# A change to a kernel

A Trainium2 kernel in Tile. Each change is traced through the code before it is run; then its result is given, and at the end why.

## The inputs

From the reference program:

~~~python
D_MODEL = 1024
BATCH = 1
SEQ = 512
DEPTH = 2
HEAD_DIM = 64
CONV_CH = D_MODEL // 4
CONV_WIDTH = 31
ATT_WIDTH = 3 * D_MODEL // 8
N_ATT_HEADS = ATT_WIDTH // HEAD_DIM
DILATION_PAIRS = ((128, 1), (512, 4), (2048, 16))
ATT_BLOCK = 128
ALIBI_MAX_EXP = 8.0
MASK_VALUE = -1e30
REC_WIDTH = 3 * D_MODEL // 8
REC_KEY_DIM = 64
REC_VAL_DIM = 64
N_REC_HEADS = REC_WIDTH // REC_VAL_DIM
REC_KEY_WIDTH = N_REC_HEADS * REC_KEY_DIM
REC_CHUNK = 64
F_TINY = 1e-30
MIX_WIDTH = CONV_CH + ATT_WIDTH + REC_WIDTH
IN_SPLITS = (CONV_CH, CONV_CH, ATT_WIDTH, ATT_WIDTH, ATT_WIDTH,
             REC_KEY_WIDTH, REC_KEY_WIDTH, REC_KEY_WIDTH, REC_WIDTH, REC_WIDTH)
IN_COLS = sum(IN_SPLITS)
D_FF = ((8 * D_MODEL // 3 + 127) // 128) * 128
FFN_CONV_WIDTH = 3
N_MOD = 6
EPS = 1e-6
CHUNK = 64
Q_BLOCK = 128
ATT_HEADS = 8
ATT_HEAD_DIM = 64
IDX_HEADS = 8
IDX_DIM = 64
TOPK_MAX = 256
ROPE_THETA = 500000.0
ROPE_FRACTION_DIV = 4
GLA_HEADS = 4
GLA_DK = 128
GLA_DV = 256
GLA_TAU = 16.0
def setup_inputs(seed=0):
    out = dict(first_inputs(seed))
    for name, value in second_inputs(seed + 1).items():
        if name != "x":
            out[name + "_2"] = value
    return out
def setup_inputs(seed=0):
    import zlib
    import numpy as np
    out = dict(_drawn_inputs(seed))
    spreads = {}
    factors = {'norm1_w': 3.302,
     'conv_a_b': 8.0,
     'ln_a_w': 6.109,
     'ln_a_b': 8.0,
     'lb_gamma': 4.219,
     'rec_norm_w': 5.41,
     'gla_w_gate_2': 2.768,
     'gla_b_gate_2': 6.17,
     'gla_norm_g_2': 8.0,
     'b_mix_out_2': 2.726,
     'conv_b_2': 5.939,
     'norm2_w': 2.877}
    for name, (base, spread) in spreads.items():
        noise = np.random.default_rng([zlib.crc32(name.encode()), seed]).standard_normal(out[name].shape)
        drawn = base * np.exp(spread * noise) if base else spread * noise
        out[name] = __import__('jax').numpy.asarray(drawn.astype(out[name].dtype))
    for name, factor in factors.items():
        out[name] = (out[name] * factor).astype(out[name].dtype)
    return out
~~~

## The kernel

This version passes the check below. Parts that the changes do not touch are left out, as marked.

~~~python
import itertools
import math
from contextlib import ExitStack, contextmanager
import numpy as np
import concourse.bass as bass
import concourse.tile as tile
from concourse import mybir
F32 = mybir.dt.float32
F32R = mybir.dt.float32r
I32 = mybir.dt.int32
U8 = mybir.dt.uint8
AF = mybir.ActivationFunctionType
OP = mybir.AluOpType
PSUM = bass.MemoryType.PSUM
D = 1024
S = 512
# ... lines 17 to 19 left out
FF = 2816
NF = FF // 128
ALPHA = 4.0 ** 0.25
SLOPES = [float(np.float32(2.0 ** (-8.0 * i / 6))) for i in range(1, 7)]
OPEN = (4, 7, 8, 0, 2, 1, 3, 16)
FILL = (100, 115)
HEADS = 93
LAG = 2
# ... lines 28 to 34 stand in the diff
IQ, GQ, AQ, AK, GR, GB, GA = 1, 5, 9, 13, 17, 25, 33
FIRST_UP = (0, NF, 1)
MIX2 = (40, 16, 8, 40, 38, 40, 96)
BANKS = {"p": 4, "s": 2, "t": 1, "o": 1}
LNEXP = "natural_log_exp_and_others"
HALF = (slice(0, 256), slice(256, 512))
FULL = slice(0, 512)
def _cols(v):
    v = np.asarray(v)
    return np.ascontiguousarray(v.reshape(-1, 128).T)
def _pack_cm(w):
    K, C = w.shape
# ... lines 47 to 50 left out
VEC1 = (("b_ada", 48), ("norm1_w", 8), ("norm2_w", 8), ("conv_a_w", 62), ("conv_a_b", 2),
# ... lines 52 to 64 left out
def _constants():
# ... lines 66 to 75 left out
    c["sib"] = m
# ... lines 77 to 79 left out
    mult = (ad <= 64) * 1 + ((ad % 4 == 0) & (ad <= 256)) * 1 + ((ad % 16 == 0) & (ad <= 1024)) * 1
    t = np.zeros((6, 128, 896), np.float32)
    for h in range(6):
        with np.errstate(divide="ignore"):
            t[h] = np.where(mult > 0, -SLOPES[h] * ad + np.log(np.maximum(mult, 1)), NEG)
# ... lines 85 to 90 left out
def host_inputs(inp):
# ... lines 92 to 107 left out
    a["w1cm"] = np.stack([_pack_cm(cm[l]) for l in range(2)])
    a["w1open"] = a["w1cm"][0, OPEN, :, :].transpose(2, 1, 0, 3)
# ... lines 110 to 157 left out
    a.update(_constants())
# ... lines 159 to 173 left out
def part(g, n):
    yield from itertools.islice(g, n)
# ... lines 176 to 178 left out
def delay(g, n, cost):
    for _ in range(n):
        yield cost
    return (yield from g)
# ... lines 183 to 191 left out
def late(g, n, f):
    yield from itertools.islice(g, n)
    f()
    return (yield from g)
class Net:
    def __init__(self, tc, I, out, es):
        self.tc, self.nc, self.I, self.out = tc, tc.nc, I, out
        self.n = 0
        self.other = self.pinned = self.unpin = None
# ... lines 201 to 207 stand in the diff
        self.wp = pool("wts")
        self.hp = pool("hid")
        self.ps = pool("psum", space=PSUM)
        self.xd = es.enter_context(tc.tile_pool(name="xd", bufs=1, space=bass.MemoryType.DRAM))
        self.ident = self.one(self.cp, [128, 128], "ident")
        self.bones = self.one(self.cp, [128, 128], "bones")
        self.ones = self.one(self.cp, [128, 128], "ones")
        nc.vector.memset(self.ones, 1.0)
    def tile(self, pool, shape, tag, bufs, dt=F32):
        self.n += 1
        return pool.tile(shape, dt, name=f"{tag}_{self.n}", tag=tag, bufs=bufs)
    def one(self, pool, shape, name, dt=F32):
        return pool.tile(shape, dt, name=name, tag=name, bufs=1)
# ... lines 221 to 229 left out
    def bank(self, tag="p", shape=None):
        return self.tile(self.ps, shape or [128, S], tag, BANKS[tag])
    def load_x(self, src):
        self.xp = self.tc.alloc_tile_pool(name="x", bufs=1, side="right", reuse_waits="tile")
# ... lines 234 to 238 left out
    def store_x(self):
        self.n += 1
        d = self.xd.tile([128, NT, S], F32, name=f"xd{self.n}", tag="xd", bufs=1)
# ... lines 242 to 244 left out
    def split(self, H, L, src, eng=None):
        self.nc.scalar.copy(H, src)
        (eng or self.nc.vector).tensor_sub(L, src, H.bitcast(F32))
    def weights(self, src, pool=None):
        n, m = src.shape[1:]
        step = 512 // m
        out = []
        for i in range(0, n, step):
            c = min(step, n - i)
            raw = self.tile(self.wp, [128, step, m], "wraw", 4)
            self.nc.sync.dma_start(raw[:, :c], src[:, i:i + c])
            H = self.tile(pool or self.wp, [128, step, m], "wH", 4 if pool else 6, F32R)
            L = self.tile(pool or self.wp, [128, step, m], "wL", 4 if pool else 6, F32R)
# ... lines 258 to 266 left out
    def dense(self, src, xs, order=None):
        return drain(self.dense_steps(src, xs, order))
    def dense_tm(self, src, xs):
        return drain(self.dense_tm_steps(src, xs))
    def dense_steps(self, src, xs, order=None):
        order = order or range(len(xs))
        p = self.bank()
        K = len(xs)
        for k0 in range(0, K, 8):
            k1 = min(K, k0 + 8)
            w = self.weights(src[:, k0:k1])
            for i in range(k0, k1):
                k = order[i]
                self.mm3(p, w[k - k0], xs[k], i == 0, i == K - 1)
                self.tick()
                yield 0.65
        return p
    def tm_step(self, p, t, k, w, xs):
        x = xs[k]
        tk = slice(t * 128, t * 128 + 128)
        ins = self.mm3(p[t // 2][:, t % 2], (x[0][:, tk], x[1][:, tk]), w, k == 0 and t % 2 == 0, k == 7,
                       skip_group_check=True)
        if k == 0:
            if t % 2:
                self.after(ins, self.opened)
            self.opened = ins
    def dense_tm_steps(self, src, xs):
        p = [self.bank(shape=[128, 2, 256]) for _ in range(2)]
# ... lines 295 to 302 left out
    def turn(self, P, srcs, xs, order, norm, starts={}):
        K = len(xs)
        order = order or range(K)
# ... lines 306 to 309 left out
        for a, sl in enumerate(HALF):
            for i, (ct, w) in enumerate(zip(srcs, last)):
                p = self.bank(TURN[a][i], [128, 256])
                for n, k in enumerate(order):
                    self.mm3(p, w[k], (xs[k][0][:, sl], xs[k][1][:, sl]), n == 0, n == K - 1)
                    if a == 1 and i == 0 and n == 6:
                        norm.begin(0)
                        norm.emit(0, range(3))
                norm.take(ct, p, sl)
        norm.emit(0, range(3, 8))
        ps = [self.bank() for _ in starts]
        for a, sl in enumerate(HALF):
            for k in range(8):
                if a == 0 and k == TURN_AT:
                    norm.begin(1)
                    norm.emit(1, range(8))
                if starts:
                    x = norm.hs[k]
# ... lines 328 to 330 left out
    def after(self, ins, first):
        self.tc.add_manual_dep(getattr(ins, "ins", ins), getattr(first, "ins", first).name,
                               mybir.DependencyInfo(mybir.DependencyClass.NoSync, mybir.DependencyReason.DATA),
                               reason="bank opened")
    def behind(self, ins):
        if self.gate is not None:
            self.after(ins, self.gate)
# ... lines 338 to 346 left out
    def table(self, ins):
        self.other = ins
    def lnexp(self):
        self.pinned = self.nc.scalar.preload_act_table_set(LNEXP)
        if self.other is not None:
            self.after(self.pinned, self.other)
    def sigmoid(self, out, src, **kw):
        ins = self.nc.scalar.activation(out, src, AF.Sigmoid, **kw)
        if self.unpin is not None:
            self.after(ins, self.unpin)
            self.unpin = None
        self.table(ins)
    def act(self, out, src, func, **kw):
        ins = self.nc.scalar.activation(out, src, func, **kw)
        if self.pinned is not None:
            self.after(ins, self.pinned)
        self.unpin = ins
    def rsqrt(self, pool, tag, bufs, p, eps, scale, shape=None):
        r = self.tile(pool, shape or list(p.shape), tag, bufs)
        self.act(r, p, AF.Ln, bias=self.epst(eps)[:p.shape[0]], scale=scale)
        self.act(r, r, AF.Exp, scale=-0.5)
        return r
class RmsNorm:
    def __init__(self, N, P, update, w, sh):
        self.N, self.P, self.update, self.w, self.sh = N, P, update, w, sh
        self.acc = N.tile(P, [128, S], "y", 4)
        self.hs, self.r = [], None
    def take(self, k, p, sl):
        N, nc = self.N, self.N.nc
        self.update(k, p, sl)
        if k == 0:
            nc.scalar.square(self.acc[:, sl], N.x[k][:, sl])
        else:
            q = N.tile(self.P, [128, S], "y", 4)
            nc.scalar.square(q[:, sl], N.x[k][:, sl])
            nc.vector.tensor_add(self.acc[:, sl], self.acc[:, sl], q[:, sl])
    def begin(self, a):
        N = self.N
        p = N.bank("s", [128, 256])
        N.nc.tensor.matmul(p, N.ones, self.acc[:, HALF[a]], start=True, stop=True)
        self.r = N.rsqrt(self.P, "rs", 2, p, EPS, 1.0 / D)
    def emit(self, a, ks):
        N, nc, sl = self.N, self.N.nc, HALF[a]
        for k in ks:
            if a == 0:
                self.hs.append(N.hidden())
            H, L = (t[:, sl] for t in self.hs[k])
            x, w = N.x[k][:, sl], self.w[:, k:k + 1]
            if self.sh is None:
                nc.vector.scalar_tensor_tensor(x, x, w, self.r, op0=OP.mult, op1=OP.mult)
                N.split(H, L, x)
            else:
                sh = self.sh[:, k:k + 1]
                t = N.tile(self.P, [128, S], "y", 4)[:, :256]
                nc.vector.scalar_tensor_tensor(t, x, w, self.r, op0=OP.mult, op1=OP.mult)
                nc.scalar.activation(H, t, AF.Identity, bias=sh)
                nc.vector.scalar_tensor_tensor(L, t, sh, H.bitcast(F32), op0=OP.add, op1=OP.subtract)
def silu_c(N, P, pool):
    nc = N.nc
    c = N.one(pool, [128, D], "c")
    row = N.one(P, [1, D], "crow")
    s = N.one(P, [1, D], "csig")
    nc.sync.dma_start(row, N.I["c"])
    N.sigmoid(s, row)
    nc.vector.tensor_mul(row, row, s)
    for i in range(2):
        p = N.bank("o")
# ... lines 414 to 420 stand in the diff
        w = N.tile(pool, [128, D], "ada", bufs)
        nc.sync.dma_start(w, N.I["w_ada"][l, j])
# ... lines 423 to 429 stand in the diff
    o = OFF1[name][0]
    w = N.one(N.cp, [128, 8], f"gw{which}")
    nc.vector.scalar_tensor_tensor(w, mod[:, sc:sc + 8], 1.0, vec[:, o:o + 8], op0=OP.add, op1=OP.mult)
    return w, mod[:, sh:sh + 8]
def conv_pad(N, P, pv, pg):
    nc = N.nc
    g = N.tile(P, [128, S], "tmp", N.ntmp)
    N.sigmoid(g, pg)
    pad = N.tile(P, [128, S + 30], "pad", 2)
    nc.gpsimd.memset(pad[:, :15], 0.0)
    nc.gpsimd.memset(pad[:, S + 15:], 0.0)
    nc.vector.tensor_mul(pad[:, 15:S + 15], pv, g)
    return pad
# ... lines 443 to 456 stand in the diff
    p = N.bank("s")
    for i in range(2):
        nc.tensor.matmul(p, N.ones, ys[i], start=i == 0, stop=i == 1)
    sq = []
    for i in range(2):
        nc.vector.scalar_tensor_tensor(ys[i], p, -1.0 / 256, ys[i], op0=OP.mult, op1=OP.add)
        q = N.tile(P, [128, S], "tmp", N.ntmp)
        nc.scalar.square(q, ys[i])
        sq.append(q)
    yield 2
    p = N.bank("s")
    for i in range(2):
        nc.tensor.matmul(p, N.ones, sq[i], start=i == 0, stop=i == 1)
    r = N.rsqrt(P, "tmp", N.ntmp, p, EPS, 1.0 / 256)
    w0, b0 = OFF1["ln_a_w"][0], OFF1["ln_a_b"][0]
    for i in range(2):
        nc.vector.tensor_mul(ys[i], ys[i], r)
        nc.vector.tensor_scalar(ys[i], ys[i], vec[:, w0 + i:w0 + i + 1], vec[:, b0 + i:b0 + i + 1],
                                op0=OP.mult, op1=OP.add)
def conv_silu(N, P, ys):
    for i in range(2):
        g = N.tile(P, [128, S], "tmp", N.ntmp)
        N.sigmoid(g, ys[i])
        N.nc.vector.tensor_mul(ys[i], ys[i], g)
def values(N, P, ps, vt, g):
    v = N.tile(P, [128, 4, 256], "V", N.nv)
    for t in range(4):
        N.nc.scalar.copy(v[:, t], ps[t])
    vt[g] = v
def head_values(N, P, vt, h):
# ... lines 487 to 490 left out
    nc.scalar.copy(v[:, :, :64], src)
    nc.gpsimd.tensor_sub(v[:, :, 64:], src, v[:, :, :64].bitcast(F32))
    return v
def weighted_values(N, P, v, SH, SL, dst, n=4):
    nc = N.nc
    o = N.bank("o", [128, 256])
# ... lines 497 to 500 left out
    nc.scalar.copy(lo, o[64:128])
# ... lines 502 to 506 left out
class Recurrence:
    def __init__(self, N, P, vec, l, sib):
        self.N, self.P, self.vec = N, P, vec
        self.sib = sib
        nc = N.nc
        o = OFF1["lb_gamma"][0]
        g0, g1 = vec[:, o:o + 6], vec[:, o + 6:o + 12]
        self.lb = self.oml = None
        if l == 1:
            lb = N.one(P, [128, 6], "lb")
            oml = N.one(P, [128, 6], "oml")
            m = N.one(P, [128, 6], "lbm")
            e0 = N.one(P, [128, 6], "lbe0")
            nc.vector.tensor_max(m, g0, g1)
            nc.vector.tensor_sub(e0, g0, m)
            nc.vector.tensor_sub(lb, g1, m)
            N.act(e0, e0, AF.Exp)
            N.act(lb, lb, AF.Exp)
            nc.vector.tensor_add(e0, e0, lb)
            nc.vector.reciprocal(e0, e0)
            nc.vector.tensor_mul(lb, lb, e0)
            nc.vector.tensor_scalar(oml, lb, -1.0, 1.0, op0=OP.mult, op1=OP.add)
            self.lb, self.oml = lb, oml
        self.q, self.fk, self.done = {}, {}, set()
    def queries(self, p, j):
        N, P, nc = self.N, self.P, self.N.nc
# ... lines 533 to 537 left out
    def gates(self, p, j, i):
        N, P, nc = self.N, self.P, self.N.nc
        if i == 0:
            self.fk[j] = N.tile(P, [128, 2, S], "rF", 2), N.tile(P, [128, 2, S], "rK", 2)
        F, K = self.fk[j]
        f, k = F[:, i], K[:, 1 - i]
        N.sigmoid(f, p)
        N.sigmoid(k, p, scale=-1.0)
        if self.lb is not None:
            c = slice(2 * j + i, 2 * j + i + 1)
            nc.vector.tensor_scalar(f, f, self.oml[:, c], self.lb[:, c], op0=OP.mult, op1=OP.add)
            nc.vector.tensor_scalar(k, k, self.oml[:, c], None, op0=OP.mult)
        if i == 1:
            nc.vector.tensor_scalar(F, F, 1e-30, None, op0=OP.max)
            self.done.add(j)
    def products(self, K, Q, blocks):
        N = self.N
        ps, at = [N.bank("s") for _ in range(2)], 0
        for ks, qs in blocks:
            w = qs.stop - qs.start
            for p, r in zip(ps, (slice(0, 64), slice(64, 128))):
# ... lines 559 to 561 left out
    def start(self, j):
        N, P, nc = self.N, self.P, self.N.nc
        q, (F, K) = self.q.pop(j), self.fk.pop(j)
        s = N.tile(P, [128, S], "tmp", N.ntmp)
        nc.vector.tensor_add(s, K[:, 0], K[:, 1])
        Q = N.tile(P, [128, 2, S], "rW", 2)
        nc.vector.tensor_mul(Q, F, q[:, None, :].to_broadcast([128, 2, S]))
        T = [F]
# ... lines 570 to 574 left out
        blk = [slice(128 * i, 128 * i + 128) for i in range(4)]
        ps = self.products(s, q, [(b, b) for b in blk])
        acc = N.tile(P, [128, 2, 4, 128], "rW", 2)
        for e in range(2):
            nc.scalar.copy(acc[:, e], ps[e].rearrange("p (b t) -> p b t", b=4))
        return Q, K, T, acc
    def operands(self, n, Q, K):
        N, m = self.N, S // (2 * n)
        view = lambda t, d: pattern(t, 0, (d, 2), (2 * n, m), (1, n))
        out = []
        for t in (K, Q):
            x = N.tile(self.P, [128, S], "rS", 5)
            N.nc.scalar.copy(view(x, n), view(t, S + n))
# ... lines 588 to 594 left out
    def level(self, lev, Q, K, T, acc):
        nc, n = self.N.nc, LEVELS[lev]
        f, b = slice(0, 64), slice(64, 128)
        ops = self.operands(n, Q, K)
        self.grow(n, Q, K, T[lev])
        yield 1
        blk = [slice(128 * i, 128 * i + 128) for i in range(4)]
        ps = self.products(*ops, [(x, x) for x in blk])
# ... lines 603 to 609 stand in the diff
    def cross(self, Q, K, T, acc):
        N, P = self.N, self.P
        blk = [slice(128 * i, 128 * i + 128) for i in range(4)]
        ops = self.operands(128, Q, K)
        self.grow(128, Q, K, T[7])
        yield None
        cr = self.products(*ops, [(blk[i], blk[i ^ 1]) for i in range(4)])
        ops = self.operands(256, Q, K)
        W = []
        def near(h):
            W.append([weight_tiles(N, P) for _ in range(2)])
            for e, (SH, SL) in enumerate(W[h]):
                for c in range(2):
                    i = 2 * h + c
                    N.split(SH[:, i, blk[c]], SL[:, i, blk[c]], acc[:, e, i])
                    N.split(SH[:, i, blk[1 - c]], SL[:, i, blk[1 - c]], cr[e][:, blk[i]])
        near(0)
        for h in range(2):
# ... lines 628 to 630 left out
            far = self.products(*ops, [(blk[k0 + i], slice(256 * h, 256 * h + 256)) for i in range(2)])
# ... lines 632 to 634 left out
    def pair(self, j, vt, o):
        N, P = self.N, self.P
        yield from ready_when(lambda: j in self.done, 1)
        x = self.start(j)
        yield 1
        for lev in range(len(LEVELS)):
            yield from self.level(lev, *x)
            yield 1
        yield from ready_when(lambda: j // 2 in vt, 1)
        v = [head_values(N, P, vt, 2 * j + e) for e in range(2)]
        a = 0
        for W in self.cross(*x):
            yield 1
            if W is None:
# ... lines 649 to 653 left out
    def finish(self, o, pg, mixed):
        N, P, nc = self.N, self.P, self.N.nc
# ... lines 656 to 658 left out
        p = N.bank("s")
        nc.tensor.matmul(p, N.bones, sq, start=True, stop=True)
# ... lines 661 to 664 left out
def q_part(N, P, q, odd, scale):
    nc = N.nc
    r = slice(64, 128) if odd else slice(0, 64)
    o = slice(0, 64) if odd else slice(64, 128)
    qs = N.tile(P, [128, S], *N.qtag, F32R)
    N.behind(nc.scalar.activation(qs[r], q[r], AF.Copy, scale=scale))
    nc.vector.scalar_tensor_tensor(qs[o], q[r], scale, qs[r].bitcast(F32), op0=OP.mult, op1=OP.subtract)
    return qs, r
def low_keys(N, P):
    N.kz = [N.one(P, [128, S], f"kz{e}", F32R) for e in range(2)]
    for e, t in enumerate(N.kz):
        N.nc.gpsimd.memset(t[64 - 64 * e:128 - 64 * e].bitcast(F32), 0.0)
def qk_parts(N, P, q, k, odd, scale):
    nc = N.nc
    qs, r = q_part(N, P, q, odd, scale)
    o = slice(0, 64) if odd else slice(64, 128)
    ks = N.tile(P, [128, S], *N.ktag, F32R)
    N.behind(nc.scalar.copy(ks[r], k[r]))
    N.behind(nc.scalar.copy(ks[o], k[r]))
# ... lines 684 to 686 left out
def softmax_rows(N, P, p, bias, w):
# ... lines 688 to 690 left out
    nc.vector.tensor_tensor_reduce(s, p[:, :w], bias, -1.0, 3e38, op0=OP.add, op1=OP.min, accum_out=st[:, 0:1])
    N.act(s, s, AF.Exp, scale=-1.0, bias=st[:, 0:1], accum_out=st[:, 1:2])
    nc.vector.reciprocal(st[:, 2:3], st[:, 1:2])
    nc.vector.tensor_scalar(s, s, st[:, 2:3], None, op0=OP.mult)
    return s
def transpose_probs(N, s, nk, qt, SH, SL):
    nc = N.nc
    p = N.bank("t", [128, 4, 128])
    for kt in range(nk):
        nc.tensor.transpose(p[:, kt], s[:, 128 * kt:128 * kt + 128], N.ident)
    o = slice(128 * (qt % 2), 128 * (qt % 2) + 128)
    N.split(SH[:, :nk, o], SL[:, :nk, o], p[:, :nk])
def attention_head(N, P, q, k, vt, h, out, bias, e, causal):
# ... lines 704 to 707 left out
    for a in range(2):
# ... lines 709 to 713 left out
        for t in (2 * a, 2 * a + 1):
            tk = slice(128 * t, 128 * t + 128)
            n = t + 1 if causal else 4
            w, wm = 128 * n, max(256, 128 * n)
            p = N.bank("s")
            nc.tensor.matmul(p[:, :wm], qh[:, tk], kh[:, :wm], start=True, stop=False)
            nc.tensor.matmul(p[:, :wm], qh[:, tk], kl[:, :wm], start=False, stop=True)
            s = softmax_rows(N, P, p, bias(t), w)
# ... lines 722 to 731 left out
def opening(N, P, c, mod, vec):
    nc, I = N.nc, N.I
    acc = N.tile(P, [128, S], "acc", 1)
    nc.scalar.square(acc, N.x[0])
    N.lnexp()
    for k in range(1, NT):
        q = N.tile(P, [128, S], "sq", 3)
        nc.scalar.square(q, N.x[k])
        nc.vector.tensor_add(acc, acc, q)
    p = N.bank("s")
# ... lines 742 to 757 stand in the diff
        nc.scalar.activation(h[0], t, AF.Identity, bias=sh)
        nc.vector.scalar_tensor_tensor(h[1], t, sh, h[0].bitcast(F32), op0=OP.add, op1=OP.subtract)
        hs.append(h)
        for i, p in enumerate(ps):
            N.mm3(p, W[i], h, k == 0, k == 7)
    return hs, dict(zip(OPEN, ps))
def block1_layer(N, l, mod, vec, sib, src, step, hs, ready):
    nc, I = N.nc, N.I
# ... lines 766 to 773 stand in the diff
        vt, pads, qk = {}, [], {}
        orec = [N.tile(P, [128, S], "orec", 3) for _ in range(3)]
        oatt = [N.tile(P, [128, S], "oatt", 3) for _ in range(3)]
        def gates(j):
            yield from cm(4 + j, lambda p: rec.queries(p, j))
            for i in range(2):
                yield from cm(7 + 2 * j + i, lambda p: rec.gates(p, j, i))
        def vals(g):
            ps = yield from N.dense_tm_steps(I["w1tm"][l, g], hs)
            values(N, P, ps, vt, g)
        def conv_in():
            for i in range(2):
                pv = []
                yield from cm(i, pv.append)
                yield from cm(2 + i, lambda p: pads.append(conv_pad(N, P, pv[0], p)))
        def gate_out():
            for j in range(3):
                def take(p):
                    g = N.tile(P, [128, S], "sg", 3)
                    N.sigmoid(g, p)
                    o = OFF1["rec_norm_w"][0] + j
                    nc.vector.scalar_tensor_tensor(g, p, vec[:, o:o + 1], g, op0=OP.mult, op1=OP.mult)
                    sg.append(g)
                yield from cm(13 + j, take)
        def qk_in(j):
            ts = []
            for base in (16, 19):
                def take(p):
                    t = N.tile(P, [128, S], "qk", 4)
                    nc.scalar.copy(t, p)
                    ts.append(t)
                yield from cm(base + j, take)
            qk[j] = ts
        sg, ys, done = [], [None, None], set()
        mixed, first = [], {}
        order = (5, 6, 7, 0, 1, 2, 3, 4)
        chain = itertools.chain
        def heads(e):
            if e == 0:
                for j in range(3):
                    yield from rec.pair(j, vt, orec[j])
                N.lnexp()
                done.add("rec")
            yield from ready_when(lambda: "rec" in done, 1)
            for j in range(3):
                yield from ready_when(lambda: j in qk and (2 * j + e + 6) // 4 in vt, 1)
                yield from dilated_head(N, P, 2 * j + e, *qk[j], vt, oatt[j][64 * e:64 * e + 64])
                done.add((j, e))
        def conv():
            for i in range(2):
                yield from ready_when(lambda: len(pads) > i, 1)
                yield from conv_taps(N, P, vec, pads, ys, i)
            N.lnexp()
            yield from conv_norm(N, P, vec, ys)
            conv_silu(N, P, ys)
        def finish():
            mixed.extend(N.hidden() for _ in range(8))
            yield 0
            yield from ready_when(lambda: len(sg) == 3, 0.5)
            for i in range(3):
                yield from rec.finish(orec[i], sg[i], mixed[5 + i])
                yield 1
            for i in range(2):
                N.split(*mixed[i], ys[i])
            for j in range(2):
                yield from ready_when(lambda: {(j, 0), (j, 1)} <= done, 0.5)
                N.split(*mixed[2 + j], oatt[j])
        def out(ct):
            first[ct] = yield from N.dense_steps(I["w1out"][l, ct], mixed, order)
        drain(chain(gates(0), vals(0)))
        early = [out(ct) for ct in range(3)]
        fill = chain(conv_in(), gates(1), gates(2), vals(1), gate_out(), qk_in(0), vals(2), qk_in(1), qk_in(2),
# ... lines 846 to 852 stand in the diff
        nc.vector.scalar_tensor_tensor(x, p, mod[:, 16 + ct:17 + ct], x, op0=OP.mult, op1=OP.add)
    with N.tc.tile_pool(name="turn", bufs=1, reuse_waits="tile") as P:
        N.lnexp()
        norm = RmsNorm(N, P, update, *gated(N, mod, vec, 2, "norm2_w"))
        for ct in range(6):
            if ct < 3:
                drain(early[ct])
            norm.take(ct, first.pop(ct) if ct < 3 else N.dense(I["w1out"][l, ct], mixed, order), FULL)
        ready = N.turn(P, {ct: I["w1out"][l, ct] for ct in (6, 7)}, mixed, order, norm,
                       {i: I["w1up"][l, i] for i in FIRST_UP})
    return norm.hs, ready
def block1_ffn(N, l, mod, vec, step, hs, ready, norm, starts):
    nc, I = N.nc, N.I
    def update(ct, p, sl):
        x = N.x[ct][:, sl]
        nc.vector.scalar_tensor_tensor(x, p, mod[:, 40 + ct:41 + ct], x, op0=OP.mult, op1=OP.add)
    return ffn(N, hs, ready, I["w1up"][l], I["w1dn"][l], vec[:, OFF1["conv_f_w"][0]:OFF1["conv_f_w"][1]],
               (-1, 0, 1), AF.Gelu, None, lambda P: RmsNorm(N, P, update, *norm()), starts, step)
def block1(N, I2):
    nc, I = N.nc, N.I
    with N.tc.tile_pool(name="b1", bufs=1) as B:
        vecs = [N.one(B, [128, NV1], f"vec1_{l}") for l in range(2)]
        mods = [N.one(B, [128, 48], f"mod{l}") for l in range(2)]
        sib = N.one(B, [128, 7, 128], "sib", U8)
        fn = N.one(B, [128, 8], "fnorm")
        freq = N.one(B, [128, 1], "freq")
        with N.tc.tile_pool(name="open", bufs=1, reuse_waits="tile") as P:
            c = silu_c(N, P, B)
            nc.sync.dma_start(vecs[0], I["vec1"][0])
            N.load_x(lambda k: I["x"][:, k])
            hs, ready = opening(N, P, c, mods[0], vecs[0])
            t = N.one(P, [128, 7, 128], "sibf")
            nc.sync.dma_start(t, I["sib"])
            nc.vector.tensor_copy(sib, t)
            nc.sync.dma_start(vecs[1], I["vec1"][1])
            nc.sync.dma_start(fn, I["fnorm"])
            nc.sync.dma_start(N.ident, I["ident"])
            nc.sync.dma_start(N.bones, I["bones"])
            nc.sync.dma_start(freq, I["freq"])
        def steps(g):
            def step(n):
                for _ in range(n):
                    if next(g, 0) is not None:
                        break
            return step
# ... lines 898 to 905 stand in the diff
            hs, ready = block1_layer(N, l, mods[l], vecs[l], sib, src, step, hs, ready)
            if l == 0:
                hs, ready = block1_ffn(N, l, mods[l], vecs[l], step, hs, ready,
                                       lambda: gated(N, mods[1], vecs[1], 1, "norm1_w"),
                                       {i: I["w1cm"][1, i] for i in (4, 7, 8)})
                src = N.store_x()
            else:
                return block1_ffn(N, l, mods[l], vecs[l], step, hs, ready, lambda: (fn, None), I2)
def ffn(N, hs, ready, up, dn, taps, shifts, act, bias, norm, starts, step):
    nc = N.nc
    with N.tc.tile_pool(name="ffn", bufs=1, reuse_waits="tile") as P:
        a = []
        for j in range(NF):
            ys = []
            for s in range(2):
                ct = j + NF * s
                p = ready.pop(ct) if ct in ready else N.dense(up[ct], hs)
                step(1)
                y = N.tile(P, [128, S], "y", 4)
                c = taps[:, 3 * ct:3 * ct + 3]
                mid = shifts.index(0)
                if bias is None:
                    nc.scalar.activation(y, p, AF.Copy, scale=c[:, mid:mid + 1])
                else:
                    nc.scalar.activation(y, p, AF.Identity, scale=c[:, mid:mid + 1], bias=bias[:, ct:ct + 1])
                for i, d in enumerate(shifts):
                    if d < 0:
                        nc.vector.scalar_tensor_tensor(y[:, -d:], p[:, :S + d], c[:, i:i + 1], y[:, -d:],
                                                       op0=OP.mult, op1=OP.add)
                    elif d > 0:
                        nc.vector.scalar_tensor_tensor(y[:, :S - d], p[:, d:], c[:, i:i + 1], y[:, :S - d],
                                                       op0=OP.mult, op1=OP.add)
                ys.append(y)
            N.table(nc.scalar.activation(ys[0], ys[0], act))
            nc.vector.tensor_mul(ys[0], ys[0], ys[1])
            H = N.tile(P, [128, S], "aH", NF, F32R)
            L = N.tile(P, [128, S], "aL", NF, F32R)
            N.split(H, L, ys[0], nc.gpsimd)
            a.append((H, L))
# ... lines 945 to 951 stand in the diff
MAGIC = 12582912.0
def rope_tables(N, tab, tmp, f):
    nc = N.nc
    cs, sn, ang, k = tab[:, :S], tab[:, S:], tmp[:, :S], tmp[:, S:]
    pi = k.bitcast(I32)
    nc.sync.dma_start(pi, N.I["pos"].to_broadcast([128, S]))
    yield
    nc.vector.tensor_copy(ang, pi)
    nc.vector.tensor_scalar(ang, ang, f, None, op0=OP.mult)
    yield
    nc.vector.tensor_scalar(k, ang, 1.0 / TWO_PI, MAGIC, op0=OP.mult, op1=OP.add)
# ... lines 963 to 967 left out
    for c in (c1, c2, c3):
        nc.vector.scalar_tensor_tensor(ang, k, -c, ang, op0=OP.mult, op1=OP.add)
# ... lines 970 to 972 left out
    nc.vector.tensor_scalar(ang, sn, math.pi / 2, None, op0=OP.add)
    yield
    nc.vector.tensor_scalar(k, ang, top, None, op0=OP.is_gt)
    nc.vector.scalar_tensor_tensor(ang, k, -TWO_PI, ang, op0=OP.mult, op1=OP.add)
    nc.vector.tensor_scalar(cs, ang, -top, top, op0=OP.max, op1=OP.min)
    yield
    ins = nc.scalar.activation(tab, tab, AF.Sin)
    N.after(ins, N.other)
    N.table(ins)
    N.tabs = N.xd.tile([128, 2, S], F32, name="tabs", tag="tabs", bufs=1)
    nc.sync.dma_start(N.tabs.rearrange("p a b -> p (a b)"), tab)
class Rope:
    def __init__(self, N, P, tab):
        self.N = N
        self.cs, self.sn = tab[:, 0], tab[:, 1]
        self.ys = [N.one(P, [128, S], f"swap{i}") for i in range(3)]
        for y in self.ys:
            N.nc.gpsimd.memset(y, 0.0)
        self.n = 0
    def begin(self, x):
        y = self.ys[self.n % len(self.ys)]
# ... lines 994 to 998 left out
    def end(self, x, y):
        N, nc = self.N, self.N.nc
        for ins in (nc.vector.tensor_mul(x, x, self.cs), nc.vector.tensor_mul(y, y, self.sn)):
            N.after(ins, N.product)
        nc.vector.tensor_add(x, x, y)
def rotated(N, P, src, hs, rope, out, ready=None):
    for j in range(4):
        p = ready.pop(0) if ready else (yield from N.dense_steps(src[j], hs))
        x = N.tile(P, [128, S], "X", 8)
        N.nc.scalar.copy(x, p)
# ... lines 1009 to 1013 left out
def index_parts(N, P, p, rope):
    nc = N.nc
    mc = N.tile(P, [128, S], "tmp", N.ntmp)
    nc.scalar.copy(mc, p)
# ... lines 1018 to 1022 left out
    p = N.bank("t", [128, 4, 32])
# ... lines 1024 to 1026 left out
    nc.vector.tensor_scalar(w8, p[:, :, :8], 8.0 ** -0.5, None, op0=OP.mult)
    end = rope.begin(mc)
    kH = N.tile(P, [128, S], *N.ktag, F32R)
    def keys():
        end()
        for kl, r in zip(N.kz, (slice(0, 64), slice(64, 128))):
            nc.scalar.copy(kH[r], mc[:64])
            nc.vector.tensor_sub(kl[r], mc[:64], kH[:64].bitcast(F32))
    return glr, w8, kH, keys
def stacked(N, out, src, low):
    nc = N.nc
    for i, l in enumerate((0,) + low):
# ... lines 1039 to 1041 left out
        else:
            nc.scalar.copy(o, src)
def index_scores(N, P, iq, w8, kH, sc):
    nc = N.nc
    for h in range(8):
        yield from ready_when(lambda: len(iq) > h // 2, 1)
        qs, _ = q_part(N, P, iq[h // 2], h % 2, 0.125)
        for t in range(1, 4):
            w = 128 * (t + 1)
            tk = slice(128 * t, 128 * t + 128)
            p = N.bank("s")
# ... lines 1053 to 1056 left out
            if h == 0:
                nc.vector.tensor_scalar(sc[t][:, :w], y[:, :w], w8[:, t, 0:1], None, op0=OP.mult)
            else:
                nc.vector.scalar_tensor_tensor(sc[t][:, :w], y[:, :w], w8[:, t, h:h + 1], sc[t][:, :w],
                                               op0=OP.mult, op1=OP.add)
# ... lines 1062 to 1065 left out
def top_keys(N, P, sc):
    nc = N.nc
    for t in range(1, 4):
# ... lines 1069 to 1075 left out
        nc.vector.tensor_scalar(s, s, -1.5e30, NEG, op0=OP.is_gt, op1=OP.mult)
def sparse_attention(N, P, aq, ak, vt, bias, outs):
    def heads(e):
        for j in range(4):
            if j not in out:
                out[j] = N.tile(P, [128, S], "tmp", N.ntmp)
            yield from attention_head(N, P, aq[j], ak[j], vt, 2 * j + e, out[j][64 * e:64 * e + 64],
                                      lambda t: bias[t][:, :128 * t + 128], e, True)
            done.add((j, e))
# ... lines 1085 to 1089 left out
class Gla:
    def __init__(self, N, P, l, tri, chunks, vec):
        self.N, self.P, self.l, self.tri, self.chunks, self.vec = N, P, l, tri, chunks, vec
        self.kd, self.q, self.vt, self.o, self.outs = [], [], [], [], []
    def decays(self, glr):
        N, P, nc = self.N, self.P, self.N.nc
# ... lines 1096 to 1102 left out
        for t in range(4):
            p = N.bank("o")
# ... lines 1105 to 1107 left out
            N.act(y, y, AF.Exp, scale=-1.0)
            N.act(y, y, AF.Ln, bias=N.epst(1.0))
# ... lines 1110 to 1113 left out
        total = N.bank("t", [8, S])
        for t in range(4):
            H, L = (N.tile(P, [128, S], "tmp", N.ntmp, F32R) for _ in range(2))
            N.split(H, L, la[t])
            p = N.bank("o")
# ... lines 1119 to 1123 left out
            N.act(y, p, AF.Exp, scale=1.0 / 16)
# ... lines 1125 to 1127 left out
        N.act(e, total, AF.Exp, scale=1.0 / 16)
        yield 1
        p = N.bank("t", [128, 4, 8])
# ... lines 1131 to 1133 left out
        nc.scalar.copy(self.et, p)
    def keys(self, hs):
        for g in range(2):
            ps = yield from self.N.dense_tm_steps(self.N.I["w2tm"][self.l, g], hs)
# ... lines 1138 to 1140 left out
    def queries(self, hs):
        N = self.N
        for h in range(4):
            p = yield from N.dense_steps(N.I["w2cm"][self.l, GQ + h], hs)
            y = N.tile(self.P, [128, S], "G", 16)
            N.nc.scalar.activation(y, p, AF.Copy, scale=128.0 ** -0.5)
            self.q.append(y)
    def values(self, hs):
        N, P, nc = self.N, self.P, self.N.nc
        for h in range(4):
            ps = yield from N.dense_tm_steps(N.I["w2tm"][self.l, 2 + h], hs)
# ... lines 1152 to 1155 left out
            nc.vector.tensor_scalar(m, m, 1.0 / 256, None, op0=OP.mult)
            nc.gpsimd.tensor_sub(v, v, m[:, :, None].to_broadcast([128, 4, 256]))
            self.vt.append(v)
    def scan(self):
        N, P, nc = self.N, self.P, self.N.nc
# ... lines 1161 to 1163 left out
        for c in range(8):
            t, r = c // 2, slice(64 * (c % 2), 64 * (c % 2) + 64)
            new = [N.tile(P, [128, 2, 256], "st", 4) for _ in range(2)]
            for h in range(4):
                p = N.bank("s", [128, 256])
                mm(p, self.kd[t][r, 128 * h:128 * h + 128], self.vt[h][r, t], start=True, stop=True)
                s = new[h // 2][:, h % 2]
                if c == 0:
                    nc.scalar.copy(s, p)
                else:
                    nc.vector.scalar_tensor_tensor(s, st[h // 2][:, h % 2], self.et[:, h, c:c + 1], p,
                                                   op0=OP.mult, op1=OP.add)
# ... lines 1176 to 1186 left out
        N, nc = self.N, self.N.nc
# ... lines 1188 to 1192 left out
        N.gate = nc.scalar.copy(self.o[h][:, :, tk], self.bank[:, h])
    def norm(self, a, h):
        N, P, nc = self.N, self.P, self.N.nc
        o = self.o[h][:, :, HALF[a]]
        sq = N.tile(P, [128, 2, 256], "tmp", N.ntmp)
        nc.scalar.square(sq, o)
        nc.vector.tensor_add(sq[:, 0], sq[:, 0], sq[:, 1])
        p = N.bank("s", [128, 256])
        nc.tensor.matmul(p, N.ones, sq[:, 0], start=True, stop=True)
        r = N.rsqrt(P, "lo", 2, p, LN_EPS, 1.0 / 256)
        nc.gpsimd.tensor_mul(o, o, r[:, None, :].to_broadcast([128, 2, 256]))
    def gated(self, hs):
        N, P, nc = self.N, self.P, self.N.nc
        N.soon(3, lambda: [self.norm(1, h) for h in range(2)])
        N.soon(6, lambda: [self.norm(1, h) for h in range(2, 4)])
        for k in range(8):
            p = yield from N.dense_steps(N.I["w2cm"][self.l, GR + k], hs)
            g = N.tile(P, [128, S], "tmp", N.ntmp)
            N.sigmoid(g, p)
            gn = self.vec[:, OFF2["gla_norm_g"][0] + k:OFF2["gla_norm_g"][0] + k + 1]
            nc.vector.scalar_tensor_tensor(g, p, gn, g, op0=OP.mult, op1=OP.mult)
            nc.vector.tensor_mul(g, g, self.o[k // 2][:, k % 2])
            H = N.tile(P, [128, S], "G", 16, F32R)
            L = N.tile(P, [128, S], "G", 16, F32R)
            N.split(H, L, g, nc.gpsimd)
            self.outs.append((H, L))
class DeepNorm:
    def __init__(self, N, P, bias, g, b, out=None):
        self.N, self.P, self.bias, self.g, self.b, self.out = N, P, bias, g, b, out
        self.hs = []
        if bias is not None:
            for k in range(NT):
                N.nc.scalar.activation(N.x[k], N.x[k], AF.Identity, scale=ALPHA, bias=bias[:, k:k + 1])
        self.c, self.a1, self.a2 = (N.tile(P, [128, S], "y", 4) for _ in range(3))
    def take(self, k, p, sl):
        N, P, nc = self.N, self.P, self.N.nc
        x, c, a1, a2 = N.x[k][:, sl], self.c[:, sl], self.a1[:, sl], self.a2[:, sl]
        if k == 0:
            scale = ALPHA if self.bias is None else 1.0
            nc.vector.scalar_tensor_tensor(x, x, scale, p, op0=OP.mult, op1=OP.add)
            pc = N.bank("s")
            nc.tensor.matmul(pc, N.ones, x, start=True, stop=True)
            nc.scalar.mul(c, pc, 1.0 / 128)
            nc.vector.tensor_sub(x, x, c)
            for j in range(1, NT):
                nc.vector.scalar_tensor_tensor(N.x[j], N.x[j], scale, c, op0=OP.mult, op1=OP.subtract)
            nc.scalar.square(a2, x)
            nc.gpsimd.tensor_copy(a1, x)
        else:
            nc.vector.tensor_add(x, x, p)
            q = N.tile(P, [128, S], "y", 4)[:, sl]
            nc.scalar.square(q, x)
            nc.gpsimd.tensor_add(a1, a1, x)
            nc.vector.tensor_add(a2, a2, q)
    def begin(self, a):
        N, P, nc = self.N, self.P, self.N.nc
        p = [N.bank("s", [128, 256]) for _ in range(2)]
        for t, acc in zip(p, (self.a1, self.a2)):
# ... lines 1251 to 1256 left out
        N.act(r, r, AF.Ln, bias=N.epst(LN_EPS))
        N.act(r, r, AF.Exp, scale=-0.5)
    def emit(self, a, ks):
        N, nc, sl = self.N, self.N.nc, HALF[a]
# ... lines 1261 to 1273 left out
def block2(N, hs, ready, out):
    nc, I = N.nc, N.I
    N.ntmp, N.vbufs, N.nv = 4, 2, 4
    N.qtag, N.ktag = ("qs", 2), ("ks", 2)
    with N.tc.tile_pool(name="b2", bufs=1) as B:
        tri = N.one(B, [128, 128], "tri", F32R)
        with N.tc.tile_pool(name="tri", bufs=1) as P:
# ... lines 1281 to 1292 left out
        for l in range(2):
            vec = N.tile(B, [128, NV2], "vec2", 1)
            nc.sync.dma_start(vec, I["vec2"][l])
            V = lambda n: vec[:, OFF2[n][0]:OFF2[n][1]]
            src = N.store_x()
            N.drop_x()
            with N.tc.tile_pool(name="mix2", bufs=1, reuse_waits="tile") as P:
                chain = itertools.chain
# ... lines 1301 to 1333 left out
                drain(chain(gla.gated(hs), att_values(), gates_b()))
# ... lines 1335 to 1351 left out
            with N.tc.tile_pool(name="turn", bufs=1, reuse_waits="tile") as Q:
                N.lnexp()
                norm = DeepNorm(N, Q, V("b_mix_out"), V("ln1_g"), V("ln1_b"))
                for ct in range(6):
                    norm.take(ct, N.dense(I["w2out"][l, ct], mixed), FULL)
                ready = N.turn(Q, {ct: I["w2out"][l, ct] for ct in (6, 7)}, mixed, None, norm,
                               {i: I["w2up"][l, i] for i in FIRST_UP})
            hs, ready = ffn(N, norm.hs, ready, I["w2up"][l], I["w2dn"][l], V("conv_w"), (-2, -1, 0),
# ... lines 1360 to 1364 left out
def build(tc, I, out):
    with ExitStack() as es:
        N = Net(tc, I, out, es)
        hs, ready = block1(N, second_starts(I, 0))
        block2(N, hs, ready, out)
        N.drop_x()
def kernel(**inputs):
# ... lines 1372 to 1374 left out
    arrays, I = {}, {}
    for name, a in host_inputs(inputs).items():
        arrays["in_" + name] = a
        I[name] = nc.dram_tensor("in_" + name, a.shape, mybir.dt.from_np(a.dtype), kind="ExternalInput").ap()
# ... lines 1379 to 1384 left out
~~~

## The check

Each version is built for the chip and then run in the instruction-level simulator with its race detector on. The run must end, and the outputs must be finite and agree with the reference within bounds. A version can fail by a data race, a semaphore race, a deadlock, NaN or inf, wrong values, a read of memory that it has not written, or a refusal by the build. The simulator fills memory that was never written with NaN and refuses most reads of bytes that still belong to an earlier tile. Tile gives a tile its slot at its first write; tiles of one tag take their slots in the order in which the code first writes them, while other ready work may be reordered; a deadlock over slots is found when the kernel is built.

## Change 1, to the kernel above

~~~diff
--- before.py
+++ after.py
@@ -28,7 +28,7 @@
 OPEN_TAGS = "ppppssto"
 TURN = ("ot", "pp")
 TURN_AT = 3
-CONV = (0, 210)
+CONV = (0, 150)
 LEVELS = (1, 2, 4, 8, 16, 32, 64)
 NEG = -1e30
 ROPE_LAG = 10
@@ -201,7 +201,7 @@
         self.ntmp, self.vbufs, self.nv = 4, 2, 3
         self.qtag = self.ktag = ("rS", 5)
         self.pending = []
-        self.gate = None
+        self.gate = self.level = None
         nc = self.nc
         pool = lambda name, **k: es.enter_context(tc.tile_pool(name=name, bufs=1, **k))
         self.cp = pool("const")
@@ -414,7 +414,7 @@
         nc.tensor.matmul(p, N.ones[0:1], row[:, S * i:S * i + S], start=True, stop=True)
         nc.scalar.copy(c[:, S * i:S * i + S], p)
     return c
-def ada(N, l, c, mod, vec, order, pool, bufs):
+def ada(N, l, c, mod, order, pool, bufs, vec=None):
     nc = N.nc
     for j in order:
         yield
@@ -423,7 +423,9 @@
         ins = nc.vector.scalar_tensor_tensor(w, w, 1.0, c, op0=OP.mult, op1=OP.mult, accum_out=mod[:, j:j + 1])
         if bufs == 1:
             N.after(ins, N.product)
-        nc.vector.tensor_add(mod[:, j:j + 1], mod[:, j:j + 1], vec[:, j:j + 1])
+    if vec is not None:
+        cols = slice(order[0], order[-1] + 1)
+        nc.vector.tensor_add(mod[:, cols], mod[:, cols], vec[:, cols])
 def gated(N, mod, vec, which, name):
     nc = N.nc
     sh, sc = (0, 8) if which == 1 else (24, 32)
@@ -443,14 +445,17 @@
 def conv_taps(N, P, vec, pads, ys, i):
     nc = N.nc
     pad = pads[i]
-    y = N.tile(P, [128, S], "cv", 2)
+    y = N.bank("t")
     w0, b0 = OFF1["conv_a_w"][0] + 31 * i, OFF1["conv_a_b"][0] + i
     nc.scalar.activation(y, pad[:, :S], AF.Identity, scale=vec[:, w0:w0 + 1], bias=vec[:, b0:b0 + 1])
     for j in range(1, 31):
         yield 1
         w = vec[:, w0 + j:w0 + j + 1]
-        nc.vector.scalar_tensor_tensor(y, pad[:, j:j + S], w, y, op0=OP.mult, op1=OP.add)
-    ys[i] = y
+        ins = nc.vector.scalar_tensor_tensor(y, pad[:, j:j + S], w, y, op0=OP.mult, op1=OP.add)
+        if N.level is not None:
+            N.after(ins, N.level)
+    ys[i] = N.tile(P, [128, S], "cv", 2)
+    nc.scalar.copy(ys[i], y)
 def conv_norm(N, P, vec, ys):
     nc = N.nc
     yield 1
@@ -603,7 +608,8 @@
         for e in range(2):
             p = ps[e].rearrange("p (b t) -> p b t", b=4)
             if n < 64:
-                nc.vector.copy_predicated(acc[:, e], self.sib[:, lev, None, :].to_broadcast([128, 4, 128]), p)
+                self.N.level = nc.vector.copy_predicated(
+                    acc[:, e], self.sib[:, lev, None, :].to_broadcast([128, 4, 128]), p)
             else:
                 nc.scalar.copy(acc[f, e, :, 64:], p[f, :, 64:])
                 nc.scalar.copy(acc[b, e, :, :64], p[b, :, :64])
@@ -742,16 +748,19 @@
     nc.tensor.matmul(p, N.ones, acc, start=True, stop=True)
     r = N.rsqrt(P, "rs", 1, p, EPS, 1.0 / D)
     ps = [N.bank(t) for t in OPEN_TAGS]
-    steps = ada(N, 0, c, mod, vec, [j for k in range(8) for j in (k, 8 + k)], P, 6)
+    steps = ada(N, 0, c, mod, [j for k in range(8) for j in (k, 8 + k)], P, 6)
     next(steps)
     o = OFF1["norm1_w"][0]
+    wb = N.tile(P, [128, 8], "wb", 1)
+    nc.vector.scalar_tensor_tensor(wb, vec[:, 8:16], 1.0, vec[:, o:o + 8], op0=OP.add, op1=OP.mult)
     hs = []
     for k in range(NT):
         for _ in range(2):
             next(steps, None)
         W = N.weights(I["w1open"][k])
         w, sh = N.tile(P, [128, 1], "w1", 2), mod[:, k:k + 1]
-        nc.vector.scalar_tensor_tensor(w, mod[:, 8 + k:9 + k], 1.0, vec[:, o + k:o + k + 1], op0=OP.add, op1=OP.mult)
+        nc.scalar.activation(w, mod[:, 8 + k:9 + k], AF.Identity, scale=vec[:, o + k:o + k + 1], bias=wb[:, k:k + 1])
+        nc.scalar.activation(sh, sh, AF.Identity, bias=vec[:, k:k + 1])
         t = N.tile(P, [128, S], "nt", 2)
         nc.vector.scalar_tensor_tensor(t, N.x[k], w, r, op0=OP.mult, op1=OP.mult)
         h = N.hidden()
@@ -766,8 +775,9 @@
     N.drop_x()
     with N.tc.tile_pool(name="mix1", bufs=1, reuse_waits="tile") as P:
         def cm(i, take):
-            p = ready.pop(i) if i in ready else (yield from N.dense_steps(I["w1cm"][l, i], hs))
-            step(1)
+            new = i not in ready
+            p = (yield from N.dense_steps(I["w1cm"][l, i], hs)) if new else ready.pop(i)
+            step(new)
             take(p)
         rec = Recurrence(N, P, vec, l, sib)
         low_keys(N, P)
@@ -846,7 +856,7 @@
                      finish(), *[part(g, 7) for g in early])
         weave((heads(0), HEADS), (delay(heads(1), LAG, 1), HEADS + LAG), (fill, FILL[l]), (delay(conv(), CONV[0], 1), CONV[1]))
         N.split(*mixed[4], oatt[2])
-    step(3)
+    step(4)
     N.load_x(src)
     def update(ct, p, sl):
         x = N.x[ct][:, sl]
@@ -898,8 +908,9 @@
         def tables():
             yield from rope_tables(N, N.tile(B, [128, D], "ada", 1), c, freq)
         src = lambda k: I["x"][:, k]
-        work = itertools.chain(ada(N, 0, c, mods[0], vecs[0], range(16, 48), B, 1),
-                               ada(N, 1, c, mods[1], vecs[1], range(48), B, 1),
+        parts = [(0, 16), (16, 24), (24, 40), (40, 48)]
+        work = itertools.chain(*[ada(N, l, c, mods[l], range(*r), B, 1, vecs[l])
+                                 for l, r in [(0, r) for r in parts[1:]] + [(1, r) for r in parts]],
                                [None] * 50, tables())
         step = steps(work)
         for l in range(2):
@@ -945,7 +956,9 @@
         N.lnexp()
         norm = norm(P)
         for ct in range(NT - 1):
-            norm.take(ct, N.dense(dn[ct], a), FULL)
+            p = N.dense(dn[ct], a)
+            step(1)
+            norm.take(ct, p, FULL)
         ps = N.turn(P, {NT - 1: dn[NT - 1]}, a, None, norm, starts)
     return norm.hs, ps
 TWO_PI = 2.0 * math.pi
~~~

### Trace

1. Hunks in order.
   - `CONV` second figure 210 becomes 150: the weave share of the convolution.
   - `self.gate = self.level = None`: a new attribute of `Net`.
   - `ada` loses its per-column bias add and takes an optional `vec`. The add becomes one slice add after the loop.
   - `conv_taps`: `y` moves from SBUF tag "cv" to PSUM tag "t" (one bank). Taps get a NoSync edge to `N.level`, and a final copy fills a "cv" tile.
   - `Recurrence.level` stores the `copy_predicated` instruction.
   - `opening`: new tile "wb"; `w` and `sh` are now formed on ScalarE.
   - `cm`: `step(new)` in place of `step(1)`.
   - `step(3)` becomes `step(4)`.
   - `work` is split into parts (16,24), (24,40), (40,48) for layer 0 and all four parts for layer 1.
   - `ffn`: seven extra `step(1)` calls in the down projection.

2. `opening`. `ada(N, 0, c, mod, [...], P, 6)` has `vec=None`, so columns arrive without bias. `next(steps)` stops at the first yield; at k=0 two resumes emit columns 0 and 8, and at k=7 columns 7 and 15. The scale is mod·norm + wb, with wb = (b+1)·norm, which equals (mod+b+1)·norm. `wb` is written before the loop from `vec[:, 8:16]`, and `b_ada` stands first in `VEC1`. The shift `sh` is biased in place before `activation(h[0], t, ..., bias=sh)` reads it. Scale and bias are [128,1] operands, a form the Trainium skill's ScalarE page allows. Nothing wrong here.

3. `conv_taps` in PSUM. The first instruction is an fp32 ScalarE write into PSUM. Each tap reads `pad` (SBUF) and `y` (PSUM), so it has one PSUM tensor input, within the limit on the Trainium skill's PSUM page. `y` is one 2 KiB bank of 512 fp32.
   Can tag "t" block? In layer 0 `OPEN_TAGS = "ppppssto"` puts ct 3 in "t", and `conv_pad` for i=1 is its reader. All of cts 0, 2, 1, 3 are in `ready`, so `conv_in` takes them without yielding, and both pads exist when `len(pads) > 0` is first seen true. The reader of ct 3 therefore precedes the first write of `y`.
   In layer 1 only 4, 7 and 8 are ready, in "p" banks, so "t" is free after `turn`. The second `y` waits for the copy of the first, which depends on pads and taps. A transpose wanting "t" waits for that copy, and the taps need no transpose. No cycle appears.

4. `N.level`. It is set in `Recurrence.level` from a VectorE instruction already emitted, and the taps are VectorE too. Each edge points backwards in program order, so the edges alone form no cycle. `Net` prints no method of that name.

5. `work` and `step`. `steps.step(n)` calls `next(g, 0)` n times, stopping at a value that is not None. Each `ada` yields before it works on a column, so m resumes emit m−1 columns, and a part's bias add comes with the resume that enters the next part.
   - Part (16,24) complete with bias: 9 resumes.
   - Part (24,40): 8+16+1 = 25 resumes.
   - Part (40,48): 33.
   - Layer 1 parts: 49, 57, 73, 81.

6. Who needs them first? After the weave and `step(4)`, `block1_layer` evaluates `gated(N, mod, vec, 2, "norm2_w")`. There `sh, sc = 24, 32`, and it issues `scalar_tensor_tensor(w, mod[:, sc:sc + 8], 1.0, ...)`, reading columns 32 to 39. It also returns columns 24 to 31 as shifts. Have 25 resumes been made by then in layer 0?

7. Count for layer 0. `cm` is called for 22 cts: gates 4..12 (9), conv 0..3 (4), gate_out 13..15 (3), qk 16..21 (6). `ready` holds the eight of `OPEN` = 4, 7, 8, 0, 2, 1, 3, 16.
   - gates(0): 4, 7, 8 ready, 0 steps.
   - conv_in: 0 steps.
   - gates(1): 5, 9, 10, 3 steps. gates(2): 6, 11, 12, 3 steps.
   - gate_out: 3 steps.
   - qk_in: 19, 17, 20, 18, 21, 5 steps (16 is ready).

   That makes 14. With `step(4)` it is 18. Could another caller advance `work` earlier? `step` is created after `opening`, `ada` there is a separate generator, `vals` and `out` never call `step`, and the ffn calls come later. So the total is 18.
   Against the passing code: 22 + 3 = 25, and 25 resumes emit the 24 columns 16..39, exactly what `gated` needs. The old constant agrees with this count.

8. Consequence. 18 resumes emit 17 columns: 16..32. Part (16,24) has its bias, so the `update` columns 16..23 are right. Part (24,40) has only columns 24..32, without bias. Columns 33..39 of `mods[0]` have no writer before `gated` in program order. Tile derives dependencies from the traced order, so the later `accum_out=mod[:, j:j + 1]` writes become writes after this read; they are not pulled ahead of it. `mods[0]` is `N.one(B, [128, 48], "mod0")`, with bufs 1, written so far only in columns 0..32. The read of `mod[:, 32:40]` therefore touches seven columns per partition that nothing has written. Those hold NaN by the simulator's fill, or a former tile's bytes if the addresses were reused. Shifts 24..31 would also lack their bias and give wrong finite values.

9. Remaining needs. Layer 0's ffn makes 44 steps before `norm(P)`: 62 resumes, above the 33 and 49 required. Seven more give 69. Layer 1 has 19 new cts plus `step(4)`: 92, above 73 and 81. `tables` starts at resume 131; layer 1's ffn reaches 136 before its own `norm`, with 7 more after. Whether that drains every yield of `rope_tables` rests on lines left out, and it lies after the fault anyway.

10. Weighing. The PSUM accumulator, the "t" sharing and the opening arithmetic hold. The step budget of layer 0 does not: 18 resumes against 25, on every schedule, because program order fixes it. The first thing met is `gated` reading `mods[0]` columns 33..39 before any write. NaN in `w` and in the hidden tiles would follow from it, and the missing bias on columns 24..31 ranks behind. The forecast is a failure as a read of memory that was never written, with NaN downstream as the next most likely label.

Verdict before the run: it reads memory that it has not written, or goes out of bounds (chance of passing: 4 in 100).

### Result

The version read memory that it had not written, or went out of bounds.

~~~text
RuntimeError: Attempt to read data for sbuf tensor mod0_78 (id: 11) accessed memory that's partially uninitialized
~~~

## Trying a fix

Steps 7 and 8 already found this: `mod0_78` is `mods[0]`, read by `gated` at columns 32 to 39 after 14 + 4 = 18 resumes. A repair must supply 25. Raising `step(4)` to `step(11)` does so and keeps `step(new)` for the ready banks.

~~~diff
--- before.py
+++ after.py
@@ -857,5 +857,5 @@
         weave((heads(0), HEADS), (delay(heads(1), LAG, 1), HEADS + LAG), (fill, FILL[l]), (delay(conv(), CONV[0], 1), CONV[1]))
         N.split(*mixed[4], oatt[2])
-    step(4)
+    step(11)
     N.load_x(src)
     def update(ct, p, sl):
~~~

14 + 11 = 25 resumes emit columns 16 to 39 and add the bias of part (24, 40) before `gated`. Layer 1 holds 106 resumes at that point, past the 81 its columns need and short of 131, so the extra ones draw only `None`. `tables` then starts at step 25 of layer 1's 44 up-projection steps, earlier than before. A fault in the PSUM taps or the sine table could still have been hidden; that seems less likely than a pass. Chance of passing: 86 in 100.

The patched version passed the check.

The run confirms that 25 resumes suffice before `gated` in layer 0, and the patch cures the fault; the patched version was not run on a chip. It keeps every hunk but gives up some spreading: seven more column loads and products follow the weave in a row, in layer 0. Restoring `step(1)` in `cm` beside `step(4)` would reach 26, but takes back part of the change.

## Why change 1 failed

The deciding rule, that memory is written before it is read, is stated under the check. Before the change `cm` advanced `work` for every ct, ready or not, and that protected the read.

A chip would be harmed (not run): by the code, the scales of seven columns would come from bytes that nothing had filled, and columns 24 to 32 would lack the bias.

The trace in hindsight. The forecast was right, and steps 7 and 8, which decided it, hold. The second fault of step 8, no bias yet on columns 24 to 31, is gone in the patched version: the slice add is emitted at resume 25, before `gated`. Step 9 left the draining of `rope_tables` open because of left-out lines. The failing message does not settle it, and the passing run, with more resumes, shows only that the larger budget is enough in the simulator. The PSUM accumulator of step 3 is kept by the patched version, so the simulator accepts it there.

To carry over. When a change alters how often a background generator is advanced, or where it emits its last write, recount the resumes made before each reader in every layer, including the resume lost to a yield that comes before the work.
